# A change to a kernel

A Trainium2 kernel in Tile for eight cores. Each change is traced through the code before it is run; then its result is given, and at the end why.

## The inputs

From the reference program:

~~~python
D_MODEL = 2048
BATCH = 1
SEQ = 256
DEPTH = 1
EPS = 1e-6
SSM_D_INNER = 2 * D_MODEL
SSM_HEAD_DIM = 64
SSM_N_HEADS = SSM_D_INNER // SSM_HEAD_DIM
SSM_N_GROUPS = 8
SSM_HEADS_PER_GROUP = SSM_N_HEADS // SSM_N_GROUPS
SSM_D_STATE = 128
SSM_CONV = 4
SSM_CHUNK = 128
SSM_CONV_DIM = SSM_D_INNER + 2 * SSM_N_GROUPS * SSM_D_STATE
SSM_PROJ = SSM_D_INNER + SSM_CONV_DIM + SSM_N_HEADS
GDN_N_HEADS = 16
GDN_HEAD_K = 128
GDN_HEAD_V = 256
GDN_KEY_DIM = GDN_N_HEADS * GDN_HEAD_K
GDN_VAL_DIM = GDN_N_HEADS * GDN_HEAD_V
GDN_CONV = 4
GDN_CHUNK = 64
GDN_CONV_DIM = 2 * GDN_KEY_DIM + GDN_VAL_DIM
GDN_PROJ = GDN_CONV_DIM + GDN_VAL_DIM + 2 * GDN_N_HEADS
N_BRANCHES = 2
GATE_PROJ = N_BRANCHES * D_MODEL
IN_PROJ = SSM_PROJ + GDN_PROJ + GATE_PROJ
PEER_HEADS = 8
PEER_N_KEYS = 128
PEER_N_EXPERTS = PEER_N_KEYS * PEER_N_KEYS
PEER_D_KEY = 256
PEER_HALF = PEER_D_KEY // 2
PEER_TOPK = 16
PEER_TOKEN_BLOCK = 128
kernel_name = "hybrid_ssd_gdn_peer_block"
~~~

The reference program's inputs, by name, type and shape, before any split over the cores:

~~~text
x: bfloat16 [1, 256, 2048]
mix_norm_w: bfloat16 [1, 2048]
w_in: bfloat16 [1, 2048, 26720]
gate_b: bfloat16 [1, 2, 2048]
ssm_conv_w: bfloat16 [1, 4, 6144]
ssm_conv_b: bfloat16 [1, 6144]
ssm_dt_bias: bfloat16 [1, 64]
ssm_a_log: bfloat16 [1, 64]
ssm_d: bfloat16 [1, 64]
ssm_norm_w: bfloat16 [1, 4096]
gdn_conv_w: bfloat16 [1, 4, 8192]
gdn_dt_bias: bfloat16 [1, 16]
gdn_a_log: bfloat16 [1, 16]
gdn_norm_w: bfloat16 [1, 256]
w_branch_ssm: bfloat16 [1, 4096, 2048]
w_branch_gdn: bfloat16 [1, 4096, 2048]
w_out: bfloat16 [1, 2048, 2048]
ffn_norm_w: bfloat16 [1, 2048]
peer_w_q: bfloat16 [1, 2048, 2048]
peer_sub_keys: bfloat16 [1, 8, 2, 128, 128]
peer_u: bfloat16 [1, 16384, 2048]
peer_v: bfloat16 [1, 16384, 2048]
final_norm_w: bfloat16 [2048]
~~~

## The kernel

This version passes the check below. Parts that the changes do not touch are left out, as marked.

~~~python
from concourse import mybir
import concourse.bass as bass
from concourse.masks import make_identity
from concourse.kernels.custom_comms.mesh import (
    tile_mesh_allgather_device,
    tile_mesh_alltoall_device,
)
ACT = mybir.ActivationFunctionType
ALU = mybir.AluOpType
AX = mybir.AxisListType
F32 = mybir.dt.float32
BF16 = mybir.dt.bfloat16
I32 = mybir.dt.int32
U32 = mybir.dt.uint32
GRP = [list(range(8))]
EPS = 1e-6
GB = 10304
def input_shard_spec():
    c8 = ("core_a", "core_b", "hbm")
    return {
        "w_branch_ssm": (None, None, c8),
        "w_branch_gdn": (None, None, c8),
# ... lines 23 to 35 left out
DBG = None
def kernel(tc, ins, outs):
    nc = tc.nc
    V, S, G, T, SY = nc.vector, nc.scalar, nc.gpsimd, nc.tensor, nc.sync
# ... lines 40 to 42 left out
    def dump(name, ap, shape, dt=F32):
        if DBG is not None:
            d = nc.dram_tensor("dbg_" + name, list(shape), dt)
            G.dma_start(out=d[tuple(slice(None) for _ in shape)], in_=ap)
            DBG.append("dbg_" + name)
    from contextlib import ExitStack
    with ExitStack() as es:
        cst = es.enter_context(tc.tile_pool(name="cst", bufs=1))
        wp = es.enter_context(tc.tile_pool(name="wp", bufs=1))
        ur = es.enter_context(tc.tile_pool(name="ur", bufs=2))
        mid_es = ExitStack()
        mid = mid_es.enter_context(tc.tile_pool(name="mid", bufs=1))
        wk = mid_es.enter_context(tc.tile_pool(name="wk", bufs=2))
        ps = es.enter_context(tc.psum_pool(name="ps", bufs=3))
        ps2 = es.enter_context(tc.psum_pool(name="ps2", bufs=2))
        def rsq1(x, src, scale):
            S.activation(x, src, ACT.Sqrt, bias=epst[0:x.shape[0]], scale=scale)
            V.reciprocal(x, x)
        def acc():
            return ps.tile([128, 512], F32, name="acc", tag="acc")
        def ch():
            return ps.tile([128, 512], F32, name="ch", tag="ch")
        def tpb(dt=BF16):
            return ps2.tile([128, 8, 128], dt, name="tpb", tag="tpb")
        def W16(name, slot):
            return wp.tile([128, 8192], BF16, name=name, tag=f"s{slot}")
        ET = mybir.EngineType
# ... lines 70 to 74 left out
        for tt in range(2):
            for hf in range(2):
                SY.dma_start(out=xs[:, tt, hf * 1024:hf * 1024 + 1024], in_=xv[:, tt, hf * 1024:hf * 1024 + 1024])
        warm = wk.tile([128, 512], BF16, name="warm", tag="warm", bufs=1)
        V.memset(warm[:], 0.0)
# ... lines 80 to 82 left out
        epst = cst.tile([128, 1], F32, name="epst")
        V.memset(epst[:], EPS)
        S.preload_act_table(ACT.Sqrt)
        cw = ur.tile([5, 2048], BF16, name="cw", tag="u")
# ... lines 87 to 90 left out
        itm = ur.tile([128, 1024], I32, name="itm", tag="u")
        iv = itm[:].rearrange("p (a b) -> p a b", a=8)
        mwr = iv[0:16, 6, 0:64].bitcast(BF16)
        S.dma_start(out=mwr, in_=ins["mix_norm_w"][0].rearrange("(a b) -> a b", a=16))
        S.dma_start(out=cw[0:4, 0:512].rearrange("p (a c) -> p a c", a=2),
                    in_=gcw[:, 0:4096].rearrange("p (a c) -> p a c", a=2)[:, :, bass.ds(pid * 256, 256)])
        S.dma_start(out=cw[0:4, 512:1024], in_=gcw[:, bass.ds(pid * 512 + 4096, 512)])
        S.dma_start(out=cw[0:4, 1024:1536], in_=scw[:, bass.ds(pid * 512, 512)])
        S.dma_start(out=cw[0:4, 1536:1792].rearrange("p (a c) -> p a c", a=2),
                    in_=scw[:, 4096:6144].rearrange("p (a c) -> p a c", a=2)[:, :, bass.ds(pid * 128, 128)])
        win = ins["w_in"][0].rearrange("(ko p) n -> p ko n", p=128)
        def load_w(cols, t):
            n = sum(w for _, _, w in cols)
            tv = t[:, 0:16 * n].rearrange("p (ko n) -> p ko n", ko=16)
            o = 0
            for base, mul, w in cols:
                for kh in range(2):
                    SY.dma_start(out=tv[:, kh * 8:kh * 8 + 8, o:o + w],
                                 in_=win[:, kh * 8:kh * 8 + 8, bass.ds(pid * mul + base, w)])
                o += w
            return tv
        w_qk = load_w([(GB, 256, 256), (GB + 2048, 256, 256)], W16("w_qk", 0))
        w_x = load_w([(4096, 512, 256), (4096 + 256, 512, 256)], W16("w_x", 2))
        wsm = cst.tile([128, 16, 12], BF16, name="wsm")
# ... lines 115 to 117 left out
        sb12 = cst.tile([128, 12], BF16, name="sb12")
        V.memset(sb12[:], 0.0)
        al10 = cst.tile([128, 10], BF16, name="al10")
# ... lines 121 to 126 left out
        gnw = cst.tile([128, 256], BF16, name="gnw")
# ... lines 128 to 133 left out
        dsk = cst.tile([128, 8], BF16, name="dsk")
        SY.dma_start(out=dsk[:], in_=ins["ssm_d"][0].partition_broadcast(128))
        snw = cst.tile([128, 512], BF16, name="snw")
# ... lines 137 to 139 left out
        ident = cst.tile([128, 128], BF16, name="ident")
        make_identity(nc, ident[:])
        onesf = cst.tile([128, 128], F32, name="onesf")
        V.memset(onesf[:], 1.0)
        maskU = cst.tile([128, 128], BF16, name="maskU")
# ... lines 145 to 151 left out
        tri = cst.tile([128, 128], F32, name="tri")
        G.affine_select(tri[:], onesf[:], pattern=[[1, 128]], compare_op=ALU.is_ge, fill=0.0, base=0, channel_multiplier=-1)
        G.affine_select(maskU[:], maskU[:], pattern=[[1, 128]], compare_op=ALU.is_ge, fill=-30000.0, base=0, channel_multiplier=-1)
        pT = mid.tile([128, 14, 260], BF16, name="pT")
        G.memset(pT[:, :, 0:3], 0.0)
        Mk = mid.tile([128, 7, 128], BF16, name="Mk")
        mixT = cst.tile([128, 16], F32, name="mixT")
        pt = tpb()
# ... lines 160 to 162 left out
        ss = cst.tile([128, 2], F32, name="ss")
        rsB = cst.tile([128, 256], F32, name="rsB")
        cwT = cst.tile([128, 14, 5], F32, name="cwT")
        for tt in range(2):
            for hf in range(2):
                pt = ps.tile([128, 8, 128], BF16, name="xt", tag="acc") if tt else tpb()
                for k in range(8):
                    ko = hf * 8 + k
                    T.transpose(pt[:, k, :], xs[:, tt, ko * 128:(ko + 1) * 128], ident[:])
                if tt or not hf:
                    V.tensor_tensor(xnT[:, hf * 8:hf * 8 + 8, tt * 128:(tt + 1) * 128], pt[:],
                                    mixT[:, hf * 8:hf * 8 + 8].unsqueeze(2).to_broadcast([128, 8, 128]), ALU.mult)
                else:
                    S.activation(xn[:, 0, :], xs[:, 0, :], ACT.Square, accum_out=ss[:, 0:1])
                    for k in range(8):
# ... lines 178 to 182 left out
        dgs = wk.tile([128, 2, 128], F32, name="dgs", tag="dgs", bufs=1)
        for tt in range(2):
            V.tensor_scalar(dgs[:, tt, :], ident[:], ss[:, tt:tt + 1], None, ALU.mult)
        free = {}
        live = {}
        evt = {}
        NB = {"acc": 3, "ch": 3, "tpb": 2, "sc": 4, "wz": 4, "yo": 1, "rr": 1}
        HOP = 0.2
        scr = [None]
        SCR = {"y1": 0, "yo": 2048, "wz": 3072, "y": 5120, "jk": 6144, "xdt": 7168}
        table = [None]
        def al(tag, shape=None, dt=None, bufs=2):
            NB.setdefault(tag, bufs)
            if tag == "acc":
                t = acc()
            elif tag == "ch":
                t = ch()
            elif tag == "tpb":
                t = tpb()
            elif tag in SCR:
                o = SCR[tag] + len(live.get(tag, [])) % bufs * (1024 if dt == F32 else 512)
                t = scr[0][:, o:o + (1024 if dt == F32 else 512)]
                if dt == F32:
                    t = t.bitcast(F32)
                if len(shape) == 3:
                    t = t.rearrange("p (a b) -> p a b", a=shape[1])
            else:
                t = wk.tile(shape, dt, name=tag, tag=tag, bufs=bufs)
            live.setdefault(tag, []).append([True, id(t), t])
            return t
        def fr(*ts):
            for t in ts:
                for l in live.values():
                    for e in l:
                        if e[2] is t:
                            e[0] = False
        def can(tag):
            l = live.get(tag, [])
            nb = NB.get(tag, 2)
            return len(l) < nb or not l[-nb][0]
        class Thr:
            pass
        thr = []
        def spawn(g, at=0.0, pr=1):
            t = Thr()
            t.g, t.ready, t.pr, t.req, t.eng = g, at, pr, None, None
            adv(t)
        def adv(t):
            try:
                t.req = next(t.g)
                if t not in thr:
                    thr.append(t)
            except StopIteration:
                if t in thr:
                    thr.remove(t)
        def st(*eng, a=(), w=(), bg=False, at=0.0):
            return (eng, a, w, bg, at)
        now = [0.0]
        def run():
            while thr:
                best = None
                for t in thr:
                    eng, a, w, bg, at = t.req
                    if any(x not in evt for x in w) or any(not can(x) for x in a):
                        continue
                    s = max([t.ready, at] + [evt[x] + HOP for x in w])
                    if eng:
                        s = max(s, t.ready + (HOP if t.eng != eng[0][0] else 0.0 if t.eng == "PE" else 0.06))
                        s = max(s, free.get(eng[0][0], 0.0))
                        if t.pr and len(eng[0]) > 2 and table[0] != eng[0][2]:
                            s += 1.3
                    key = (s + 0.06 * t.pr, t.pr)
                    if best is None or key < best[0]:
                        best = (key, t, s)
                if best is None:
                    raise RuntimeError("stuck: %s" % [(t.g.__name__, t.req[1], [x for x in t.req[2] if x not in evt]) for t in thr])
                _, t, s = best
                eng, a, w, bg, at = t.req
                now[0] = s
                for e in eng:
                    d = e[1]
                    if len(e) > 2 and table[0] != e[2]:
                        table[0] = e[2]
                        d += 1.28
# ... lines 267 to 269 left out
                if not bg:
                    t.ready = s
                    t.eng = eng[-1][0] if eng else None
                now[0] = s
                adv(t)
        def done(name):
            evt[name] = now[0]
        qk = mid.tile([128, 2, 512], BF16, name="qk")
        vv = mid.tile([128, 2, 512], BF16, name="vv")
        xx = mid.tile([128, 2, 512], BF16, name="xx")
        Bn = mid.tile([128, 128], BF16, name="Bn")
        BT = mid.tile([128, 256], BF16, name="BT")
        CT = mid.tile([128, 256], BF16, name="CT")
        cvt = W16("cvt", 7)
        UT = [None] * 4
        co = {g: cvt[:, n * 1024:n * 1024 + 1024].rearrange("p (a b) -> p a b", a=4) for n, g in enumerate((0, 8, 4))}
        def cslot(n):
            return cvt[:, 3072 + n * 512:3584 + n * 512].bitcast(F32)
        def tile_thr(j, a):
            yield st(("DVE", .34))
            V.tensor_tensor(pT[:, j, 3:259], a[:, 0:256], rsB[:], ALU.mult)
            fr(a)
            dst = BT[:] if j == 12 else CT[:] if j == 13 else co[j // 4 * 4][:, j % 4, :]
            def tap(k):
                return pT[:, j, k:k + 256]
            ca = cslot({12: 8, 13: 9}.get(j, j if j < 4 else j - 2))
            if j >= 8 and j < 12:
                yield st(("DVE", .33))
                V.tensor_scalar(ca, tap(0), cwT[:, j, 0:1], cwT[:, j, 4:5], ALU.mult, ALU.add)
            else:
                yield st(("ACT", .42))
                S.activation(ca, tap(0), ACT.Identity, bias=cwT[:, j, 4:5], scale=cwT[:, j, 0:1])
# ... lines 302 to 307 left out
        def tile_pool(j, a):
# ... lines 309 to 334 left out
        def group_thr(j0):
            for tt in range(2):
# ... lines 337 to 340 left out
                if j0 == 4:
                    yield st(("ACT", .7))
                    for h in range(2):
                        S.mul(vv[:, tt, h * 256:(h + 1) * 256].rearrange("p (a b) -> p a b", a=2), pt[:, h * 2:h * 2 + 2, :], beta[:, tt, h:h + 1])
                else:
                    yield st(("DVE", .34))
                    V.tensor_copy((qk if j0 == 0 else xx)[:, tt, :].rearrange("p (a b) -> p a b", a=4), pt[:, 0:4, :])
                fr(pt)
                done(f"g{j0}{tt}")
        def bn_thr():
            yield st(("PE", .07), a=("tpb",), w=("c12",))
            pt = al("tpb")
            T.transpose(pt[:, 0, :], BT[:, 0:128], ident[:])
            yield st(("DVE", .14))
            V.tensor_copy(Bn[:], pt[:, 0, :])
            fr(pt)
            done("Bn")
        negA = cst.tile([128, 10], F32, name="negA")
        sm = cst.tile([128, 2, 12], F32, name="sm")
        sp = cst.tile([128, 2, 10], F32, name="sp")
        beta = cst.tile([128, 2, 2], F32, name="beta")
        dta = cst.tile([128, 2, 10], F32, name="dta")
        dt3 = wk.tile([128, 3, 32], F32, name="dt3", bufs=1)
        cs = cst.tile([128, 2, 20], F32, name="cs")
        ncs = cst.tile([128, 2, 10], F32, name="ncs")
        rs3 = wk.tile([96, 128], BF16, name="rs3", bufs=1)
        rsr = wk.tile([96, 2, 128], F32, name="rsr", bufs=1)
        rsm = wk.tile([96, 128], BF16, name="rsm", bufs=1)
        ecs = cst.tile([128, 2, 10], F32, name="ecs")
        tend = cst.tile([128, 2, 10], F32, name="tend")
        sel3 = cst.tile([96, 32], BF16, name="sel3")
        dec = mid.tile([128, 2, 10, 128], BF16, name="dec")
        def small_thr():
# ... lines 374 to 412 left out
            for tt, h0, n in ((0, 8, 2), (1, 8, 2), (0, 0, 4), (0, 4, 4), (1, 0, 4), (1, 4, 4)):
                yield st(("PE", .14 * n), a=("ch",))
                R = al("ch")
# ... lines 416 to 425 left out
        def mk_thr():
            yield st(("DVE", .2))
            V.tensor_tensor(xr, ii, jj, ALU.bitwise_xor)
            for k in range(7):
                yield st(("DVE", .45))
                sh = iv[:, 3 + k % 3, :]
                V.tensor_scalar(sh, xr, k, None, ALU.logical_shift_right)
                V.tensor_scalar(Mk[:, k, :], sh, 1, None, ALU.is_equal)
            done("mk")
        gb = cst.tile([128, 2, 2], F32, name="gb")
        skT = cst.tile([128, 2, 128], F32, name="skT")
# ... lines 437 to 449 left out
        LT = mid.tile([128, 4, 128], BF16, name="LT")
        AT = mid.tile([128, 4, 128], BF16, name="AT")
        kdec = mid.tile([128, 2, 128], BF16, name="kdec")
        gq = mid.tile([128, 2, 2, 128], BF16, name="gq")
        rqk = cst.tile([128, 2, 4], F32, name="rqk")
        rkb = cst.tile([128, 2, 2], F32, name="rkb")
        rkbg = cst.tile([128, 2, 2], F32, name="rkbg")
        rqg = cst.tile([128, 2, 2], F32, name="rqg")
        rke = cst.tile([128, 2, 2], F32, name="rke")
        XTs = [None, None]
        def rsq_steps(x, shape):
            a = wk.tile(list(shape), F32, name="rq_a", tag="rqa", bufs=8)
            b = wk.tile(list(shape), F32, name="rq_b", tag="rqb", bufs=8)
            ai = a[:].bitcast(I32)
            V.tensor_scalar(ai, x.bitcast(I32), 1, None, ALU.logical_shift_right)
            V.tensor_scalar(ai, ai, -1.0, float(0x5F3759DF), ALU.mult, ALU.add)
            for it in range(2):
                V.scalar_tensor_tensor(b[:], a[:], -0.5, a[:], ALU.mult, ALU.mult)
                V.tensor_tensor(b[:], b[:], x, ALU.mult)
                V.scalar_tensor_tensor(x if it == 1 else a[:], b[:], 1.5, a[:], ALU.add, ALU.mult)
        def gdn_thr(tt):
            yield st(("ACT", 1.2), w=(f"g0{tt}",), a=("jk",))
# ... lines 472 to 481 left out
            if tt == 0:
                V.tensor_tensor(rke[:, tt, :], rqk[:, tt, 2:4], tend[:, tt, 8:10], ALU.mult)
            else:
                V.tensor_tensor(rkbg[:, tt, :], rkb[:, tt, :], ecs[:, tt, 8:10], ALU.mult)
                V.tensor_tensor(rqg[:, tt, :], rqk[:, tt, 0:2], ecs[:, tt, 8:10], ALU.mult)
            nt = 3 if tt == 0 else 5
            for h in range(2):
                q_ = qk[:, tt, h * 128:(h + 1) * 128]
# ... lines 490 to 495 left out
                if tt == 0:
                    yield st(("ACT", .2), bg=True)
                    S.mul(kdec[:, h, :], k_, rke[:, tt, h:h + 1])
                else:
                    yield st(("ACT", .4))
                    S.mul(nn[:, 3, :], k_, rkbg[:, tt, h:h + 1])
# ... lines 502 to 510 left out
                if tt == 1:
                    yield st(("ACT", .3), bg=True)
                    S.copy(gq[:, h, :, :], pt[:, 3:5, :])
                fr(pt)
                yield st(("PE", .13), a=("ch",), w=(f"d{tt}8",))
# ... lines 516 to 523 left out
            def mkck(k):
                ck = al(f"ck{tt}", [128, 2, 128], BF16, 2)
                V.tensor_tensor(ck[:], L2, Mk[:, k, :].unsqueeze(1).to_broadcast([128, 2, 128]), ALU.mult)
                return ck
            yield st(("DVE", .4), a=(f"ck{tt}",), w=("mk",))
            ck = mkck(0)
            XT = al(f"XT{tt}", [128, 2, 128], BF16, 2)
            X = al(f"X{tt}", [128, 2, 128], BF16, 2)
# ... lines 532 to 541 left out
            for k in range(1, 7):
# ... lines 543 to 565 left out
                if k < 6:
# ... lines 567 to 569 left out
                    X = Xn
# ... lines 571 to 574 left out
                XT = XTn
# ... lines 576 to 578 left out
        h0t = mid.tile([128, 512], BF16, name="h0")
        ysum = [None, None]
        def ssd_thr(tt):
# ... lines 582 to 592 left out
            cb = al("cb", [128, 128], BF16, 2)
            S.copy(cb[:], pcb[:, 0:128])
            fr(pcb)
            scs = []
            for q in range(2):
                yield st(("DVE", .34), a=("sc",), w=(f"d{tt}{q * 4}",))
                sc = al("sc", [128, 4, 128], BF16, 4)
                V.tensor_tensor(sc[:], dec[:, tt, q * 4:q * 4 + 4, :], cb[:].unsqueeze(1).to_broadcast([128, 4, 128]), ALU.mult)
                scs.append(sc)
            fr(cb)
            yield st(("PE", .27), a=("ch",))
# ... lines 604 to 610 left out
            if tt == 0:
                yield st(("DVE", .6), a=("sc",))
                xde = al("sc", [128, 4, 128], BF16, 4)
                xdev = xde[:].rearrange("p a b -> p (a b)").rearrange("p (a b) -> p a b", a=8)
                V.tensor_tensor(xdev, xdt[:], tend[:, 0, 0:8].unsqueeze(2).to_broadcast([128, 8, 64]), ALU.mult)
# ... lines 616 to 620 left out
                yield st(("ACT", .48))
                S.copy(h0t[:], p_h[:])
                fr(p_h)
                done("h0")
            else:
                fr(xdt)
                yield st(("PE", .27), a=("ch",), w=("h0",))
# ... lines 628 to 638 left out
        vn = mid.tile([128, 2, 512], BF16, name="vn")
        S1 = mid.tile([128, 2, 256], BF16, name="S1")
        osum = pT[:].rearrange("p a b -> p (a b)")[:, 0:2048].bitcast(F32).rearrange("p (a b) -> p a b", a=2)
        def scan_thr():
            for tt in range(2):
# ... lines 644 to 661 left out
                if tt == 0:
# ... lines 663 to 666 left out
                    yield st(("ACT", .48))
                    S.copy(S1[:], p_s[:].rearrange("p (a b) -> p a b", a=2))
                    fr(p_s)
                    done("S1")
                spawn(out_thr(tt), now[0])
        def out_thr(tt):
# ... lines 673 to 681 left out
            oss = wk.tile([128, 2], F32, name="oss", bufs=6)
# ... lines 683 to 693 left out
        yT = cst.tile([128, 2, 2, 4, 128], BF16, name="yT")
        yb = {}
        def z_thr(br, tt, a):
# ... lines 697 to 700 left out
            if br == 0:
# ... lines 702 to 706 left out
                oss = wk.tile([128, 2], F32, name="oss", bufs=6)
# ... lines 708 to 714 left out
                V.scalar_tensor_tensor(y[:], y1[:], oss[:, 0:1], snw[:], ALU.mult, ALU.mult)
            else:
                yield st(("DVE", .6), w=(f"og{tt}",), a=("y",))
                y = al("y", [128, 512], BF16, 2)
# ... lines 719 to 733 left out
        gT = cst.tile([128, 2, 2, 256], BF16, name="gT")
        def gate_thr(g, ct, a):
            yield st(("DVE", .34), w=("gb",))
            V.tensor_tensor(a[:, 0:256], a[:, 0:256], rsB[:], ALU.mult)
            yield st(("ACT", .36, "exp"))
            S.activation(gT[:, g, ct, :], a[:, 0:256], ACT.Tanh, bias=gb[:, g, ct:ct + 1], scale=0.5)
            fr(a)
            if ct == 1:
                yield st(("DVE", .2))
                V.tensor_scalar(gT[:, g, :, :], gT[:, g, :, :], 0.5, 0.5, ALU.mult, ALU.add)
        def main_thr():
            def proj(w, wo, j, at):
                yield st(("PE", .264), a=("acc",), at=at)
                a = al("acc")
                for c in range(8):
                    if c:
                        yield st(("PE", .264))
                    for ko in range(c * 2, c * 2 + 2):
                        T.matmul(a[:, 0:256], w[:, ko, wo:wo + 128], xnT[:, ko, :], start=ko == 0, stop=ko == 15)
                return a
            for i in range(4):
                a = yield from proj(w_qk, i * 128, i, 0)
# ... lines 756 to 765 left out
            for i in range(4):
                a = yield from proj(w_x, i * 128, 8 + i, TX[i // 2])
                spawn((tile_thr if i < 2 else tile_pool)(8 + i, a), now[0])
# ... lines 769 to 771 left out
            for i in range(4):
                a = yield from proj(w_v, i * 128, 4 + i, TV)
                spawn(tile_pool(4 + i, a), now[0])
            for q in range(2):
                UT[q] = W16(f"UT{q}", 2 - q)[:].rearrange("p (k e) -> p k e", k=16)
                SY.dma_start_transpose(out=UT[q], in_=ins["peer_u"][0, q * 512:(q + 1) * 512])
            w_gt = load_w([(22624, 256, 256), (24672, 256, 256)], W16("w_gt", 6))
            for br, w, at in ((0, w_zs, TZS), (1, w_zg, TZG)):
                for tt in range(2):
                    yield st(("PE", .264), a=("acc",), at=at)
                    a = al("acc")
                    for c in range(16):
                        if c:
# ... lines 785 to 797 left out
        pt = tpb()
# ... lines 799 to 803 left out
        TX = (26.5, 29.7)
        TSM = 30.0
        TBC = (35.6, 38.6)
        TV = 45.5
        TZS = 52.3
        TZG = 58.7
        TGT = 65.0
# ... lines 811 to 823 left out
        for tt in range(2):
            spawn(gdn_thr(tt), 0, 0)
        for tt in range(2):
            spawn(ssd_thr(tt), 0, 1)
        spawn(scan_thr(), 0, 0)
        run()
        if DBG is not None:
            print({k: round(v, 1) for k, v in evt.items()})
        yall = [yb[br][:].rearrange("p (u r c t) -> p u r c t", u=2, r=8, c=4) for br in range(2)]
        uv = ins["peer_u"][0].rearrange("(i p) d -> i p d", p=128)
        urow = {}
        def stage_ur(i):
            t = ur.tile([128, 2048], BF16, name="u", tag="u")
            SY.dma_start(out=t[:], in_=uv[i])
            urow[i] = t[:]
        ust = []
        def stage(i, gate):
            if not ust:
                ust.append(W16("ust", 6)[:].rearrange("p (a d) -> p a d", a=4))
            urow[i] = ust[0][:, i - 10, :]
            S.copy(urow[i][0:1, 0:1], gate)
            SY.dma_start(out=urow[i], in_=uv[i])
        def load_b(nm, slot):
            tv = W16(nm, slot)[:].rearrange("p (k n) -> p k n", k=32)
            src = ins[nm][0].rearrange("(k p) n -> p k n", p=128)
            for q in range(2):
                SY.dma_start(out=tv[:, q * 16:q * 16 + 16, :], in_=src[:, q * 16:q * 16 + 16, :])
            return tv
        stage_ur(8)
        stage_ur(9)
        wbs = load_b("w_branch_ssm", 7)
        wbg = load_b("w_branch_gdn", 0)
        xres = cst.tile([128, 512], BF16, name="xres")
        wff = cst.tile([64, 512], BF16, name="wff")
        xw = ins["x"][0].rearrange("(u r t) d -> u r t d", u=2, r=8)
        for b in range(4):
            cols = slice(b * 512, (b + 1) * 512)
            for u in range(2):
                SY.dma_start(out=xres[b * 32 + u * 16:b * 32 + u * 16 + 16, :], in_=ins["x"][0][bass.ds(pid * 16 + u * 128, 16), cols])
            SY.dma_start(out=wff[b * 16:(b + 1) * 16, :], in_=ins["ffn_norm_w"][0, cols].partition_broadcast(16))
        itmp = wk.tile([128, 128], I32, name="itmp", bufs=1)
        iob = cst.tile([128, 128], BF16, name="iob")
        G.iota(itmp[:], pattern=[[1, 128]], base=0, channel_multiplier=0)
        V.tensor_copy(iob[:], itmp[:])
        iof16 = cst.tile([128, 16], F32, name="iof16")
        V.tensor_copy(iof16[:], itmp[:, 0:16])
        selz = cst.tile([128, 240], BF16, name="selz")
        V.memset(selz[:], 0.0)
        with nc.allow_low_precision(reason="0/1 sums"):
            V.tensor_reduce(selz[:, 112:128], ident[:].rearrange("p (r c) -> p c r", r=8), AX.X, ALU.add)
            tm16 = wk.tile([64, 16], F32, name="tm16", bufs=1)
            V.tensor_reduce(tm16[:], ident[0:64, 0:64].rearrange("p (r c) -> p c r", r=4), AX.X, ALU.add)
        m64 = cst.tile([64, 64], F32, name="m64")
        V.tensor_scalar(m64[:].rearrange("p (r c) -> p r c", r=4), tm16[:].unsqueeze(1).to_broadcast([64, 4, 16]), 1.0 / 2048, None, ALU.mult)
        selu = cst.tile([128, 2, 64], BF16, name="selu")
        for u in range(2):
            V.tensor_copy(selu[:, u, :].rearrange("p (b t) -> p b t", b=4), ident[:].rearrange("p (b u t) -> p u b t", b=4, u=2)[:, u])
        mid_es.close()
        l8 = es.enter_context(tc.tile_pool(name="l8", bufs=1, reuse_waits="tile"))
        wk = es.enter_context(tc.tile_pool(name="wk2", bufs=2, reuse_waits="tile"))
        def A8(name, slot, shape, dt=BF16):
            return l8.tile(shape, dt, name=name, tag=f"l{slot}")
        S.preload_act_table(ACT.Sqrt)
        wo = A8("wo", 2, [128, 2, 2048])
        SY.dma_start(out=wo[:], in_=ins["w_out"][0].rearrange("(c p) n -> p c n", p=128))
        wq = A8("wq", 3, [128, 16, 256])
        def load_wq(gate):
            S.copy(wq[0:1, 0, 0:1], gate)
            SY.dma_start(out=wq[:], in_=ins["peer_w_q"][0].rearrange("(k p) n -> p k n", p=128))
        ev = [0]
        def evac(o, i):
            ev[0] += 1
            if ev[0] % 2:
                V.tensor_copy(o, i)
            else:
                S.copy(o, i)
        UTSLOT = (2, 1, 4, 3)
        un = [0]
        def utr(i, hfs=(0, 1)):
            q = i // 4
            if UT[q] is None:
                UT[q] = W16(f"UT{q}", UTSLOT[q])[:].rearrange("p (k e) -> p k e", k=16)
            for hf in hfs:
                pt = ps.tile([128, 8, 128], BF16, name="ut", tag="acc")
                for k in range(8):
                    ko = hf * 8 + k
                    T.transpose(pt[:, k, :], urow[i][:, ko * 128:(ko + 1) * 128], ident[:])
                un[0] += 1
                (S.copy if un[0] % 5 in (2, 4) else V.tensor_copy)(UT[q][:, hf * 8:hf * 8 + 8, (i % 4) * 128:(i % 4 + 1) * 128], pt[:])
        tm = wk.tile([128, 2, 256], F32, name="tm", tag="t2k", bufs=2)
        for ct in range(2):
            a = ch()
            for k in range(32):
                T.matmul(a[:, 0:256].rearrange("p (u t) -> p u t", u=2), wbs[:, k, ct * 128:(ct + 1) * 128],
                         yall[0][:, :, k // 4, k % 4, :], start=k == 0, stop=k == 31)
            V.tensor_tensor(tm[:, ct, :], a[:, 0:256], gT[:, 0, ct, :], ALU.mult)
        mix = wk.tile([128, 2, 256], BF16, name="mix", tag="r1", bufs=1)
        pw = A8("pw", 0, [128, 2, 2048])
        red2 = A8("red2", 1, [128, 2, 2048])
        def bgdn(tt, ct):
            sl = slice(tt * 128, (tt + 1) * 128)
            a = ch()
            for k in range(32):
                T.matmul(a[:, 0:128], wbg[:, k, ct * 128:(ct + 1) * 128], yall[1][:, tt, k // 4, k % 4, :], start=k == 0, stop=k == 31)
            t = wk.tile([128, 128], F32, name="tms", tag="t1k", bufs=4)
            V.tensor_tensor(t[:], a[:, 0:128], gT[:, 1, ct, sl], ALU.mult)
            V.tensor_tensor(mix[:, ct, sl], t[:], tm[:, ct, sl], ALU.add)
        def wout(tt):
            sl = slice(tt * 128, (tt + 1) * 128)
            for b in range(4):
                a = ch()
                for ct in range(2):
                    T.matmul(a[:], mix[:, ct, sl], wo[:, ct, b * 512:(b + 1) * 512], start=ct == 0, stop=ct == 1)
                evac(pw[:, tt, b * 512:(b + 1) * 512], a[:])
            tile_mesh_alltoall_device(tc, red2[:, tt, :], pw[:, tt, :], "R (S t) d -> S (R t) d", replica_groups=GRP)
        red2v = [None, None]
        ph = [None, None]
        def hpre(u):
            ph[u] = ch()
            T.matmul(ph[u][0:64, :], selu[:, u, :], xres[:], start=True, stop=False)
        def hsel(u):
            for b in range(4):
                T.matmul(ph[u][0:64, :], selz[:, 112 - b * 16:176 - b * 16], red2[:, u, b * 512:(b + 1) * 512], start=False, stop=b == 3)
        def tok_rs(s, m):
            p_ = ch()
            T.matmul(p_[0:m.shape[0], 0:1], m, s[:], start=True, stop=True)
            rsq1(s[:], p_[0:m.shape[0], 0:1], 1.0)
        hss = {}
        hhl = {}
        hnT = A8("hnT", 2, [128, 2, 8, 256])
        hv = [hnT[:, u].rearrange("p r (j b t) -> p r j b t", j=4, b=4) for u in range(2)]
        def hsq(u):
            hss[u] = wk.tile([64, 1], F32, name="hss")
            hjk = wk.tile([64, 512], BF16, name="hjk", tag="jk1", bufs=1)
            S.activation(hjk[:], ph[u][0:64, :], ACT.Square, accum_out=hss[u][:])
        hnr = {}
        def hrs(u):
            tok_rs(hss[u], m64[:])
            hnr[u] = wk.tile([64, 512], BF16, name="hnr", tag="r1", bufs=1)
            V.scalar_tensor_tensor(hnr[u][:], ph[u][0:64, :], hss[u][:], wff[:], ALU.mult, ALU.mult)
        def hgat(u):
            hnl = wk.tile([128, 256], BF16, name="hnl")
            pt = tpb()
            for j in range(4):
                T.transpose(pt[:, j, 0:64], hnr[u][:, j * 128:(j + 1) * 128], ident[0:64, 0:64])
            V.tensor_copy(hnl[:].rearrange("p (a b) -> p a b", a=4), pt[:, 0:4, 0:64])
            tile_mesh_allgather_device(tc, hnT[:, u], hnl[:], "R p f -> S p R f", replica_groups=GRP)
            hhl[u] = wk.tile([64, 2, 512], BF16, name="hhl")
            S.copy(hhl[u][:, 0, :], ph[u][0:64, :])
            V.tensor_tensor(hhl[u][:, 1, :], ph[u][0:64, :], hhl[u][:, 0, :], ALU.subtract)
        def hn(u, ko):
            return hv[u][:, :, ko % 4, ko // 4, :]
        def v3(a):
            return a.rearrange("p (r t) -> p r t", r=8)
        qT = wk.tile([128, 2, 256], F32, name="qT", tag="t2k", bufs=2)
        def qmm(u):
            a = ch()
            for p in range(2):
                for ko in range(16):
                    T.matmul(v3(a[:, p * 128:(p + 1) * 128]), wq[:, ko, p * 128:(p + 1) * 128], hn(u, ko), start=ko == 0, stop=ko == 15)
            S.copy(qT[:, :, u * 128:(u + 1) * 128], a[:, 0:256].rearrange("p (a b) -> p a b", a=2))
        bgdn(0, 0)
        bgdn(0, 1)
        utr(8)
        wout(0)
        r0 = red2[0:1, 0, 0:1]
        bgdn(1, 0)
        hpre(0)
        bgdn(1, 1)
        hsel(0)
        hsq(0)
        load_wq(r0)
        stage(10, r0)
        wout(1)
        hrs(0)
        hgat(0)
        utr(9)
        hpre(1)
        utr(10)
        h0 = hnT[0:1, 0, 7, 255:256]
        for i in (11, 12, 13):
            stage(i, h0)
        qmm(0)
        gall = A8("gall", 3, [128, 2, 128, 16])
        gin = A8("gin", 1, [128, 2, 8, 256])
        coef = A8("coef", 0, [128, 16, 256])
        def umm(n):
            u, i = n // 8, n % 8 * 2
            a = acc()
            for h in range(2):
                for ko in range(16):
                    T.matmul(v3(a[:, h * 128:(h + 1) * 128]), UT[i // 4][:, ko, (i % 4 + h) * 128:(i % 4 + h + 1) * 128], hn(u, ko), start=ko == 0, stop=ko == 15)
            S.activation(coef[:, i:i + 2, u * 128:(u + 1) * 128], a[:, 0:256].rearrange("p (a b) -> p a b", a=2), ACT.Gelu)
        vt = []
        vsrc = ins["peer_v"][0].rearrange("(i p) d -> p i d", p=128)
        VSLOT = (7, 0, 5, 6)
        def vload(p, gate=None):
            q, h = divmod(p, 2)
            if h == 0:
                vt.append(W16(f"V{q}", VSLOT[q])[:].rearrange("p (i d) -> p i d", i=4))
            tv = vt[q]
            if gate is not None:
                S.copy(tv[0:1, h * 2, 0:1], gate)
            SY.dma_start(out=tv[:, h * 2:h * 2 + 2, :], in_=vsrc[:, q * 4 + h * 2:q * 4 + h * 2 + 2, :])
        def scores(tt):
            psc = ch()
            for p in range(2):
                T.matmul(psc[:, p * 128:(p + 1) * 128], qT[:, p, tt * 128:(tt + 1) * 128], skT[:, p, :], start=True, stop=True)
            sc = wk.tile([128, 2, 128], F32, name="sc2", tag="t1k", bufs=4)
            S.copy(sc[:], psc[:, 0:256].rearrange("p (a b) -> p a b", a=2))
            return sc
        def top16(vals, v, ix, n):
            V.max(v[:, 0:8], vals)
            V.max_index(ix[:, 0:8], v[:, 0:8], vals)
            c2 = wk.tile([128, 256], F32, name="c2", tag="t1k", bufs=4)
            V.match_replace(c2[:, 0:n], v[:, 0:8], vals, -3e38)
            V.max(v[:, 8:16], c2[:, 0:n])
            V.max_index(ix[:, 8:16], v[:, 8:16], c2[:, 0:n])
        def routeA(tt, sc):
            v16 = wk.tile([128, 2, 16], F32, name="v16")
            i16 = wk.tile([128, 2, 16], U32, name="i16")
            for p in range(2):
                top16(sc[:, p, :], v16[:, p, :], i16[:, p, :], 128)
            i16f = wk.tile([128, 2, 16], F32, name="i16f")
            V.tensor_copy(i16f[:], i16[:])
            cand = wk.tile([128, 16, 16], F32, name="cand", tag="t1k", bufs=4)
            V.tensor_tensor(cand[:], v16[:, 0, :].unsqueeze(2).to_broadcast([128, 16, 16]),
                            v16[:, 1, :].unsqueeze(1).to_broadcast([128, 16, 16]), ALU.add)
            tv_ = wk.tile([128, 16], F32, name="tv")
            ti_ = wk.tile([128, 16], U32, name="ti")
            top16(cand[:].rearrange("p a b -> p (a b)"), tv_[:], ti_[:], 256)
            return v16, i16f, tv_, ti_
        def routeB(v16, i16f, tv_, ti_):
            info = wk.tile([128, 3, 16], BF16, name="info")
            gx = wk.tile([128, 16], F32, name="gx")
            gs = wk.tile([128, 1], F32, name="gs")
            V.tensor_scalar(gs[:], tv_[:, 0:1], -1.0, None, ALU.mult)
            S.activation(gx[:], tv_[:], ACT.Exp, bias=gs[:])
            ab = wk.tile([128, 2, 16], U32, name="ab")
            V.tensor_scalar(ab[:, 0, :], ti_[:], 4, None, ALU.logical_shift_right)
            V.tensor_scalar(ab[:, 1, :], ti_[:], 15, None, ALU.bitwise_and)
            abf = wk.tile([128, 2, 16], F32, name="abf")
            V.tensor_copy(abf[:], ab[:])
            for w in range(2):
                oh = wk.tile([128, 16, 16], F32, name="oh", tag="t1k", bufs=4)
                V.tensor_tensor(oh[:], abf[:, w, :].unsqueeze(2).to_broadcast([128, 16, 16]),
                                iof16[:].unsqueeze(1).to_broadcast([128, 16, 16]), ALU.is_equal)
                V.tensor_tensor(oh[:], oh[:], i16f[:, w, :].unsqueeze(1).to_broadcast([128, 16, 16]), ALU.mult)
                with nc.allow_low_precision(reason="indices up to 127 are exact in bf16"):
                    V.tensor_reduce(info[:, w, :], oh[:], AX.X, ALU.add)
            gs2 = wk.tile([128, 1], F32, name="gs2")
            V.tensor_reduce(gs2[:], gx[:], AX.X, ALU.add)
            V.reciprocal(gs2[:], gs2[:])
            V.tensor_scalar(info[:, 2, :], gx[:], gs2[:], None, ALU.mult)
            return info
        slots = {}
        def send_info(tt, info):
            pt = tpb()
            for w in range(3):
                T.transpose(pt[0:16, w, :], info[:, w, :], ident[:])
            i48 = wk.tile([16, 3, 128], BF16, name="i48")
            S.copy(i48[:], pt[0:16, 0:3, :])
            slot = wk.tile([128, 3, 16], BF16, name="slot")
            tile_mesh_alltoall_device(tc, slot[:], i48[:], "R k v (S t) -> S (R k) v t", replica_groups=GRP)
            slots[tt] = slot
        def slf_of(tt):
            slf = wk.tile([128, 3, 16], F32, name="slf")
            S.copy(slf[:], slots[tt][:])
            return slf
        def gates(tt, slf, t4):
            pg = ch()
            for t in range(4):
                tk = t4 * 4 + t
                A_ = wk.tile([128, 128], BF16, name="A_", bufs=8)
                B_ = wk.tile([128, 128], BF16, name="B_", bufs=8)
                V.tensor_scalar(A_[:], iob[:], slf[:, 0, tk:tk + 1], slf[:, 2, tk:tk + 1], ALU.is_equal, ALU.mult)
                V.tensor_scalar(B_[:], iob[:], slf[:, 1, tk:tk + 1], None, ALU.is_equal)
                T.matmul(pg[:, t * 128:(t + 1) * 128], B_[:], A_[:], start=True, stop=True)
            S.copy(gall[:, tt, :, t4 * 4:t4 * 4 + 4].rearrange("p i t -> p t i"), pg[:].rearrange("p (t i) -> p t i", t=4))
        def send_gates(tt):
            tile_mesh_alltoall_device(tc, gin[:, tt], gall[:, tt].rearrange("p (s i) t -> p s (i t)", s=8), "R p S f -> S p R f", replica_groups=GRP)
        def gate_coef(tt, i):
            c3 = coef[:, i, tt * 128:(tt + 1) * 128].rearrange("p (r t) -> p r t", r=8)
            V.tensor_tensor(c3, c3, gin[:, tt].rearrange("p r (i t) -> p r i t", i=16)[:, :, i, :], ALU.mult)
        sc0 = scores(0)
        def vg(p, i):
            vload(p, coef[0:1, i % 8 * 2, i // 8 * 128:i // 8 * 128 + 1])
        ra0 = routeA(0, sc0)
        hsel(1)
        hsq(1)
        umm(0)
        hrs(1)
        umm(1)
        hgat(1)
        stage_ur(14)
        stage_ur(15)
        vload(0, coef[0:1, 2, 0:1])
        info0 = routeB(*ra0)
        utr(11)
        umm(2)
        utr(12)
        umm(3)
        qmm(1)
        sc1 = scores(1)
        ra1 = routeA(1, sc1)
        vg(1, 3)
        utr(13)
        umm(4)
        utr(14)
        send_info(0, info0)
        vg(2, 4)
        utr(15)
        umm(5)
        slf0 = slf_of(0)
        vg(3, 5)
        umm(6)
        vg(4, 6)
        info1 = routeB(*ra1)
        umm(7)
        vg(5, 7)
        umm(8)
        send_info(1, info1)
        gates(0, slf0, 0)
        umm(9)
        gates(0, slf0, 1)
        slf1 = slf_of(1)
        umm(10)
        gates(0, slf0, 2)
        umm(11)
        gates(0, slf0, 3)
        send_gates(0)
        fwB = ur.tile([64, 512], BF16, name="fwB", tag="u")
        for b in range(4):
            SY.dma_start(out=fwB[b * 16:(b + 1) * 16, :], in_=ins["final_norm_w"][b * 512:(b + 1) * 512].partition_broadcast(16))
        umm(12)
        vg(6, 12)
        gates(1, slf1, 0)
        umm(13)
        gates(1, slf1, 1)
        umm(14)
        vg(7, 14)
        gates(1, slf1, 2)
        umm(15)
        gates(1, slf1, 3)
        send_gates(1)
        for i in range(16):
            gate_coef(0, i)
        S.preload_act_table(ACT.Sqrt)
        part = W16("part", 2)[:, 0:4096].rearrange("p (a b) -> p a b", a=2)
        red = A8("red", 2, [128, 2, 2048])
        def vmm(tt, b):
            a = acc()
            for i in range(16):
                T.matmul(a[:], coef[:, i, tt * 128:(tt + 1) * 128], vt[i // 4][:, i % 4, b * 512:(b + 1) * 512], start=i == 0, stop=i == 15)
            evac(part[:, tt, b * 512:(b + 1) * 512], a[:])
        def vsend(tt, b0, n):
            sl = slice(b0 * 512, (b0 + n) * 512)
            tile_mesh_alltoall_device(tc, red[:, tt, sl], part[:, tt, sl], "R (S t) d -> S (R t) d", replica_groups=GRP)
        ov = out[0].rearrange("(u r t) (b w c) -> u b w t r c", u=2, r=8, b=4, w=2)
        pf = [None, None]
        def vres(u):
            pf[u] = ch()
            for k in range(2):
                T.matmul(pf[u][0:64, :], ident[0:64, 0:64], hhl[u][:, k, :], start=k == 0, stop=False)
        def vsel(u, b, stop=False):
            T.matmul(pf[u][0:64, :], selz[:, 112 - b * 16:176 - b * 16], red[:, u, b * 512:(b + 1) * 512], start=False, stop=stop)
        fss = {}
        def fnorm1(u):
            fss[u] = wk.tile([64, 1], F32, name="fss")
            fjk = wk.tile([64, 512], BF16, name="fjk", tag="jk1", bufs=1)
            S.activation(fjk[:], pf[u][0:64, :], ACT.Square, accum_out=fss[u][:])
        def fnorm2(u):
            tok_rs(fss[u], m64[:])
            fo = wk.tile([64, 512], BF16, name="fo", tag="r1", bufs=1)
            fall = A8(f"fall{u}", (3, 1)[u], [64, 2, 8, 256])
            for w in range(2):
                cs_ = slice(w * 256, (w + 1) * 256)
                V.scalar_tensor_tensor(fo[:, cs_], pf[u][0:64, cs_], fss[u][:], fwB[:, cs_], ALU.mult, ALU.mult)
                tile_mesh_allgather_device(tc, fall[:, w], fo[:, cs_], "R p f -> S p R f", replica_groups=GRP, stream=f"out{w}")
                for b in range(4):
                    (SY if b % 2 or u == 0 else S).dma_start(out=ov[u, b, w], in_=fall[b * 16:b * 16 + 16, w, :, :])
        vmm(0, 0)
        vmm(0, 1)
# ... lines 1207 to 1232 left out
~~~

## The check

Each version is built for the chip and then run in the instruction-level simulator with its race detector on. The run must end, and the outputs must be finite and agree with the reference within bounds. A version can fail by a data race, a semaphore race, a deadlock, NaN or inf, wrong values, a read of memory that it has not written, or a refusal by the build. The simulator fills memory that was never written with NaN and refuses most reads of bytes that still belong to an earlier tile. Tile gives a tile its slot at its first write; tiles of one tag take their slots in the order in which the code first writes them, while other ready work may be reordered; a deadlock over slots is found when the kernel is built. The race detector takes semaphore waits and drains, with what follows from them, as order. Queue order serves between TensorE's matmuls and transposes, except in the row-tile case below; on another engine it does not order a compute instruction's write after an earlier compute instruction's read, whatever the distance. It also counts as data races, when nothing orders them, two engines on one PSUM bank and 32-partition quadrant, reads included; two matmuls from different row tiles of one tiling mode into one bank and quadrant; and two Pool instructions in which different Q7 cores both read or both write the same 16 partitions, the cores being counted from each operand's start partition. A wait on an engine's compute instruction covers its earlier compute instructions. Most reads of SBUF or PSUM bytes last written under another tensor's name are refused, padding included.

## Change 1, to the kernel above

~~~diff
--- before.py
+++ after.py
@@ -899,7 +899,7 @@
                 S.copy(o, i)
         UTSLOT = (2, 1, 4, 3)
         un = [0]
-        def utr(i, hfs=(0, 1)):
+        def utr(i, hfs=(0, 1), e=None):
             q = i // 4
             if UT[q] is None:
                 UT[q] = W16(f"UT{q}", UTSLOT[q])[:].rearrange("p (k e) -> p k e", k=16)
@@ -909,7 +909,7 @@
                     ko = hf * 8 + k
                     T.transpose(pt[:, k, :], urow[i][:, ko * 128:(ko + 1) * 128], ident[:])
                 un[0] += 1
-                (S.copy if un[0] % 5 in (2, 4) else V.tensor_copy)(UT[q][:, hf * 8:hf * 8 + 8, (i % 4) * 128:(i % 4 + 1) * 128], pt[:])
+                (S.copy if e == 'A' or e is None and un[0] % 5 in (2, 4) else V.tensor_copy)(UT[q][:, hf * 8:hf * 8 + 8, (i % 4) * 128:(i % 4 + 1) * 128], pt[:])
         tm = wk.tile([128, 2, 256], F32, name="tm", tag="t2k", bufs=2)
         for ct in range(2):
             a = ch()
@@ -928,13 +928,14 @@
             t = wk.tile([128, 128], F32, name="tms", tag="t1k", bufs=4)
             V.tensor_tensor(t[:], a[:, 0:128], gT[:, 1, ct, sl], ALU.mult)
             V.tensor_tensor(mix[:, ct, sl], t[:], tm[:, ct, sl], ALU.add)
-        def wout(tt):
+        def wout(tt, bs=range(4)):
             sl = slice(tt * 128, (tt + 1) * 128)
-            for b in range(4):
+            for b in bs:
                 a = ch()
                 for ct in range(2):
                     T.matmul(a[:], mix[:, ct, sl], wo[:, ct, b * 512:(b + 1) * 512], start=ct == 0, stop=ct == 1)
                 evac(pw[:, tt, b * 512:(b + 1) * 512], a[:])
+        def a2a(tt):
             tile_mesh_alltoall_device(tc, red2[:, tt, :], pw[:, tt, :], "R (S t) d -> S (R t) d", replica_groups=GRP)
         red2v = [None, None]
         ph = [None, None]
@@ -984,21 +985,25 @@
             S.copy(qT[:, :, u * 128:(u + 1) * 128], a[:, 0:256].rearrange("p (a b) -> p a b", a=2))
         bgdn(0, 0)
         bgdn(0, 1)
-        utr(8)
+        hpre(0)
         wout(0)
+        a2a(0)
         r0 = red2[0:1, 0, 0:1]
         bgdn(1, 0)
-        hpre(0)
         bgdn(1, 1)
         hsel(0)
-        hsq(0)
         load_wq(r0)
         stage(10, r0)
-        wout(1)
+        hsq(0)
+        wout(1, (0, 1))
         hrs(0)
+        hpre(1)
+        wout(1, (2, 3))
+        utr(8, (0,), "D")
         hgat(0)
+        a2a(1)
+        utr(8, (1,), "A")
         utr(9)
-        hpre(1)
         utr(10)
         h0 = hnT[0:1, 0, 7, 255:256]
         for i in (11, 12, 13):
@@ -1007,13 +1012,17 @@
         gall = A8("gall", 3, [128, 2, 128, 16])
         gin = A8("gin", 1, [128, 2, 8, 256])
         coef = A8("coef", 0, [128, 16, 256])
-        def umm(n):
+        ua = {}
+        def umm(n, hs=(0, 1)):
             u, i = n // 8, n % 8 * 2
-            a = acc()
-            for h in range(2):
+            if 0 in hs:
+                ua[n] = acc()
+            a = ua[n]
+            for h in hs:
                 for ko in range(16):
                     T.matmul(v3(a[:, h * 128:(h + 1) * 128]), UT[i // 4][:, ko, (i % 4 + h) * 128:(i % 4 + h + 1) * 128], hn(u, ko), start=ko == 0, stop=ko == 15)
-            S.activation(coef[:, i:i + 2, u * 128:(u + 1) * 128], a[:, 0:256].rearrange("p (a b) -> p a b", a=2), ACT.Gelu)
+            if 1 in hs:
+                S.activation(coef[:, i:i + 2, u * 128:(u + 1) * 128], a[:, 0:256].rearrange("p (a b) -> p a b", a=2), ACT.Gelu)
         vt = []
         vsrc = ins["peer_v"][0].rearrange("(i p) d -> p i d", p=128)
         VSLOT = (7, 0, 5, 6)
@@ -1039,11 +1048,14 @@
             V.match_replace(c2[:, 0:n], v[:, 0:8], vals, -3e38)
             V.max(v[:, 8:16], c2[:, 0:n])
             V.max_index(ix[:, 8:16], v[:, 8:16], c2[:, 0:n])
-        def routeA(tt, sc):
-            v16 = wk.tile([128, 2, 16], F32, name="v16")
-            i16 = wk.tile([128, 2, 16], U32, name="i16")
-            for p in range(2):
+        def routeA1(tt, sc, ps_, v16=None, i16=None):
+            if v16 is None:
+                v16 = wk.tile([128, 2, 16], F32, name="v16")
+                i16 = wk.tile([128, 2, 16], U32, name="i16")
+            for p in ps_:
                 top16(sc[:, p, :], v16[:, p, :], i16[:, p, :], 128)
+            return v16, i16
+        def routeA2(v16, i16):
             i16f = wk.tile([128, 2, 16], F32, name="i16f")
             V.tensor_copy(i16f[:], i16[:])
             cand = wk.tile([128, 16, 16], F32, name="cand", tag="t1k", bufs=4)
@@ -1105,37 +1117,41 @@
         def gate_coef(tt, i):
             c3 = coef[:, i, tt * 128:(tt + 1) * 128].rearrange("p (r t) -> p r t", r=8)
             V.tensor_tensor(c3, c3, gin[:, tt].rearrange("p r (i t) -> p r i t", i=16)[:, :, i, :], ALU.mult)
+        umm(0)
         sc0 = scores(0)
         def vg(p, i):
             vload(p, coef[0:1, i % 8 * 2, i // 8 * 128:i // 8 * 128 + 1])
-        ra0 = routeA(0, sc0)
         hsel(1)
         hsq(1)
-        umm(0)
+        ra0 = routeA1(0, sc0, (0,))
+        umm(1, (0,))
         hrs(1)
-        umm(1)
+        umm(1, (1,))
+        umm(2, (0,))
         hgat(1)
+        ra0 = routeA2(*routeA1(0, sc0, (1,), *ra0))
         stage_ur(14)
         stage_ur(15)
         vload(0, coef[0:1, 2, 0:1])
         info0 = routeB(*ra0)
-        utr(11)
-        umm(2)
-        utr(12)
+        umm(2, (1,))
+        utr(11, (0, 1), "A")
         umm(3)
         qmm(1)
+        utr(12, (0,), "A")
         sc1 = scores(1)
-        ra1 = routeA(1, sc1)
+        ra1 = routeA2(*routeA1(1, sc1, (0, 1)))
         vg(1, 3)
-        utr(13)
+        utr(12, (1,), "A")
         umm(4)
-        utr(14)
         send_info(0, info0)
+        utr(13, (0, 1), "A")
         vg(2, 4)
-        utr(15)
+        utr(14, (0, 1), "A")
         umm(5)
         slf0 = slf_of(0)
         vg(3, 5)
+        utr(15, (0, 1), "A")
         umm(6)
         vg(4, 6)
         info1 = routeB(*ra1)
~~~

### Trace

1. The diff, in order.
   - `utr` gains `e`, which picks the engine of the copy from tag `acc` into `UT[q]`.
   - `wout` takes a list of `b` values, and its all-to-all becomes `a2a(tt)`.
   - The first driving sequence moves `hpre(0)`, `hpre(1)`, `hsq(0)`, `utr(8)` and `a2a(1)`; tags `ch`, `acc`, `tpb`, `r1`, `l0` to `l3` and `u` are involved.
   - `umm` splits over `h` and keeps its `acc` tile in `ua`.
   - `routeA` splits into `routeA1` and `routeA2` (tags `t1k`, `v16`, `i16`).
   - The second driving sequence reorders `umm`, `utr`, `send_info(0)` and the routing.

2. `utr` selector. `e == 'A' or e is None and un[0] % 5 in (2, 4)` parses as A, or (None and the modulus). "D" gives VectorE and "A" gives ScalarE. Both read a PSUM bf16 tile and write SBUF, which the earlier form already mixed. `utr(8, (0,), "D")` writes `UT[2][:, 0:8, 0:128]` and `utr(8, (1,), "A")` writes `[:, 8:16, 0:128]`, so chunk 8 is complete. `UT[2]` is created once, at the first call, because the second finds it not None.

3. `a2a`. Every path that sent before still sends: `a2a(0)` follows `wout(0)`, and `a2a(1)` follows both halves of `wout(1)`: (0,1) and (2,3). All four 512-column blocks of `pw[:, 1]` are therefore written before the send. `r0 = red2[0:1, 0, 0:1]` is read after `a2a(0)`. The collective order becomes all-to-all 0, all-gather 0, all-to-all 1, the same on every core. The mesh functions' bodies are not printed; nothing shown makes all-gather 0 depend on all-to-all 1.

4. `ch` slots, three banks. Order of first writes: the two `tm` tiles, bgdn(0,0), bgdn(0,1), ph0, four of wout(0), bgdn(1,0), bgdn(1,1), two of wout(1), the `tok_rs` tile, ph1, two of wout(1), then qmm(0). Does ph0, held from before `wout(0)` until `hgat(0)`, starve anything? `hsel(0)` needs `red2` from `a2a(0)`, which needs four wout(0) tiles. Those cycle through the other two banks and are freed by `evac`, which needs only `pw`. The `tok_rs` tile goes after its Sqrt. Then ph0 and ph1 hold two banks, and wout(1) blocks 2 and 3 pass through the third one by one. ph0 is freed after the two `hhl` operations. At qmm(0), scores(0) and the `tok_rs` tile of `hrs(1)`, only ph1 is held. No cycle over `ch`.

5. Tag `r1`, one slot: `mix`, then `hnr[0]`, then `hnr[1]`, then `fo`. Here the order changes in a notable way. `hrs(0)` now stands before `wout(1, (2, 3))`, which reads `mix[:, ct, sl]`. So `hnr[0]`, whose first write is the `V.scalar_tensor_tensor` of `hrs(0)`, must wait for matmuls that come later in the code. Can those matmuls wait on `hnr[0]`? They need `mix`, `wo` and a `ch` bank. By step 4 the third bank is freed by the `tok_rs` Sqrt and by the evacs. `hpre(1)` needs `selu`, `xres` and a bank, all without `hnr`. The reciprocal in `rsq1` needs only the Sqrt result.
   The evac of block 2 or 3 may be on VectorE, placed later in the code than the `hnr` write. If the VectorE queue had to keep code order, the evac would stand behind the blocked write: block 2 goes to the third bank and its evac would have to run before block 3 can. But a slot is given at the first write and other ready work may be reordered, so the evac, which is ready, is placed ahead of the blocked `hnr` write. Only same-tag first writes keep order. The chain `mix` release, `hnr[0]`, `hgat(0)`, ph0 release has no edge back into `wout(1)`. The write is late, not stuck, and the release covers every reader of `mix`, so no bytes are overwritten early.

6. `l` slots. `hnT` shares `l2` with `wo`: its first write is the all-gather of `hgat(0)`, after `wout(1, (2, 3))`, the last reader of `wo`. `coef` shares `l0` with `pw`: its first write is the Gelu of `umm(0)`, after `a2a(1)` in the code, and `a2a(1)` needs nothing from `coef`. `gin` shares `l1` with `red2`, first written by `send_gates(0)`, well after `hsel(1)`. `gall` shares `l3` with `wq`, whose last reader `qmm(1)` precedes `gates(0, slf0, 0)`. All orders are forward.

7. ph0 accumulation. `hpre(0)` has start=True on its own bank, rows 0:64. `hsel(0)` adds four blocks with start=False. The Trainium skill's PSUM page has a `first_mm` matmul clear bits only in its own bank, so the wout matmuls between, in other banks, leave the sum alone. `hsq(0)` still follows `hsel(0)`, and `load_wq` and `stage(10, r0)` ahead of it only need `red2`.

8. Tag `u`, two slots: rows 8, 9, then 14, 15, then `fwB`. `stage_ur(14)` needs row 8 released by both halves of `utr(8)`, which now run after `wout(1)` yet before the call. Row 10 to 13 of `ust` are staged before their `utr` calls. Closed.

9. `umm` split. For n=1, `umm(1, (0,))` allocates `ua[1]`, writes columns 0:128; `umm(1, (1,))` writes 128:256 and runs Gelu. The second group's start clears the bank's bits when the first group has finished, so its data stays. For n=2 the tile is held over `hgat(1)` and the routing; the next `acc` tile is that of `utr(11)`, after `umm(2, (1,))`. At most two are open. For n=15 the default covers both halves in one call.

10. `UT` readiness. umm(4) reads chunks 8 and 9, umm(5) 10 and 11, umm(6) 12 and 13, umm(7) 14 and 15. In the new order utr(11) precedes umm(3), utr(12) umm(4), utr(13) and utr(14) umm(5), utr(15) umm(6). Every chunk is written before its first reader. Later n from 8 up read complete tiles.

11. Gates into `vload`. `coef[0:1, 2, 0:1]` comes from umm(1), finished before `vload(0, ...)`. `vg(1, 3)` reads index 6 from umm(3), `vg(2, 4)` index 8 from umm(4), `vg(3, 5)` index 10 from umm(5). Each call follows its producer.

12. Routing split. `routeA1(0, sc0, (0,))` creates `v16` and `i16` and fills p=0; the second call receives both through `*ra0` and fills p=1 before `routeA2` reads `i16[:]`. `routeA2` has `v16` as a parameter, so `return v16, i16f, tv_, ti_` resolves. In `t1k`, four slots, `sc0` is held meanwhile with one or two `c2` tiles; nothing between the two calls takes that tag. `info0` exists before the earlier `send_info(0, info0)`.

13. Weighing. The partly omitted thread functions are untouched. The riskiest new access is the write of `hnr[0]` into the single `r1` slot while `mix` still has readers ahead of it in the code. It closes because `T.matmul(a[:], mix[:, ct, sl], ...)` of blocks 2 and 3 and their `evac` depend on nothing from `hnr`, so the scheduler can place them first. A slot deadlock is the residual risk; no race, unwritten read or wrong index was found. The forecast is a pass.

Verdict before the run: it passes the check (chance of passing: 80 in 100).

### Result

The version deadlocked.

~~~text
concourse.bass_interp.DeadlockException: Deadlock detected!
Tile hnT_1632 (needed by I-1857, InstRemoteDMABroadcastHostgenTriggerAnt from custom_comms/mesh.py::135) is waiting for a slot of tag 'l2' of pool 'l8' (bufs=1); all of that tag's slots are held by wo_1557.
Tile hnr_1826 (needed by I-1827, InstTensorScalarPtr from kernel.py::964) is waiting for a slot of tag 'r1' of pool 'wk2' (bufs=1); all of that tag's slots are held by mix_1629.
Tile ch_1834 (needed by I-1835, InstMatmult from kernel.py::936) is waiting for a slot of tag 'ch' (without tag= or offset=, a tile's tag is its name) of pool 'ps' (bufs=3); all of that tag's slots are held by ch_1706, ch_1828, ch_1830.
If the tiles on a line above must be live at the same time, raise bufs= for their tag or give some of them another tag.
Core 0, ins I-1833, InstTensorCopy from kernel.py::897 deadlocked waiting for instruction I-1827, InstTensorScalarPtr from kernel.py::964 to start in instruction I-1833
Core 0, ins I-1836, InstMatmult from kernel.py::936 deadlocked waiting for instruction I-1835, InstMatmult from kernel.py::936 to start in instruction I-1836
Core 0, ins I-1837, InstTensorCopy from kernel.py::899 deadlocked waiting for instruction I-1836, InstMatmult from kernel.py::936 to complete in instruction I-1837
Core 0, ins I-1840, InstMatmult from kernel.py::910 deadlocked waiting for instruction I-1836, InstMatmult from kernel.py::936 to start in instruction I-1840
Core 0, ins I-1841, InstMatmult from kernel.py::910 deadlocked waiting for instruction I-1840, InstMatmult from kernel.py::910 to start in instruction I-1841
Core 0, ins I-1842, InstMatmult from kernel.py::910 deadlocked waiting for instruction I-1840, InstMatmult from kernel.py::910 to start in instruction I-1842
Core 0, ins I-1843, InstMatmult from kernel.py::910 deadlocked waiting for instruction I-1842, InstMatmult from
~~~

## Trying a fix

`hnr_1826` waits for the `r1` slot of `mix_1629`, whose readers include the last two blocks of `wout(1)`. Banks `ch_1706`, `ch_1828` and `ch_1830` hold ph0, ph1 and block 2, so block 3 (`ch_1834`) has none. Block 2's evac, number 7 in `evac`, is VectorE's I-1833, queued behind the `hnr` write I-1827. Step 5 dismissed this order; the set-off is `hrs(0)` before `wout(1, (2, 3))`. `hnT_1632` waits for `wo_1557`, which the same matmuls read. The last line is cut. A repair must put only the `hnr` write after those blocks. Splitting `hrs` there keeps the early `tok_rs` and needs no further SBUF, whose left-out total is unknown. The `hrs(1)` call has no such later reader.

~~~diff
--- before.py
+++ after.py
@@ -961,4 +961,5 @@
         def hrs(u):
             tok_rs(hss[u], m64[:])
+        def hnw(u):
             hnr[u] = wk.tile([64, 512], BF16, name="hnr", tag="r1", bufs=1)
             V.scalar_tensor_tensor(hnr[u][:], ph[u][0:64, :], hss[u][:], wff[:], ALU.mult, ALU.mult)
@@ -1000,4 +1001,5 @@
         hpre(1)
         wout(1, (2, 3))
+        hnw(0)
         utr(8, (0,), "D")
         hgat(0)
@@ -1127,4 +1129,5 @@
         umm(1, (0,))
         hrs(1)
+        hnw(1)
         umm(1, (1,))
         umm(2, (0,))
~~~

Block 2's evac now precedes the `hnr[0]` write on VectorE, frees the third `ch` bank, and block 3 can run. Then `mix` and `wo` are released forward. `tok_rs` needs neither `r1` nor `wo`, and its bank is freed by the Sqrt. Tile sizes and counts stay the same. The remaining risk is a second fault in the later order, such as all-to-all 1 behind all-gather 0, or a held `acc` tile; none was found in the printed lines. Chance of passing: 88 in 100.

The patched version passed the check.

The run confirms that moving the `hnr[0]` write behind blocks 2 and 3 cures the deadlock; the patched version was not run on a chip. `tok_rs` keeps its place, and the early position of that one write is given up; with `r1` kept, it had to wait for `mix` anyway. "A repair must put only the `hnr` write after those blocks" is too strong: a slot for `hnr` that `mix` does not hold would also cut the cycle.

## Why change 1 failed

The rule is that the later VectorE copy did not pass the blocked write on its engine; it comes from the message, and the pass agrees with it. Before change 1 two things protected these lines. All of `wout(1)` ran before `hrs(0)`, so every reader of `mix` preceded the `hnr[0]` write, and `hpre(1)` took its bank only after `hgat(0)`.

On a chip. The build stops while the instructions are being ordered, so no program exists and nothing reaches a chip.

The trace in hindsight. Step 5 reached the very place and dismissed it. It noted that block 2's evac "would have to run before block 3 can", then closed with "the evac, which is ready, is placed ahead of the blocked `hnr` write". That other ready work may be reordered is a permission, not a promise that it happens, and the message shows the evac waiting for the write to start. By that same wait, its "Only same-tag first writes keep order" and its "no edge back into `wout(1)`" are false.

It also left "block 2 or 3 may be on VectorE" uncounted; `ev[0] % 2` with six earlier evacs settles block 2 on VectorE. Step 4 had already left one bank for blocks 2 and 3, but ended "No cycle over `ch`" without joining that to `r1`. Its "pass through the third one by one" is false, since block 3 never got that bank, and so is step 5's "The write is late, not stuck". Step 13 repeated the assumption in "depend on nothing from `hnr`": block 3 depends on it through that bank and engine.

To carry over. When a change moves the first write of a tile ahead of the last readers of its slot's old tile, check whether those readers need, directly or through other waits, an instruction that stands behind the blocked write on its engine, such as the copy that frees a bank, and do not count on the scheduler to lift that instruction past it.
